# A change to a kernel

A Trainium2 kernel in Tile. Each change is traced through the code before it is run; then its result is given, and at the end why.

## The inputs

From the reference program:

~~~python
D_MODEL = 2048
BATCH = 1
SEQ = 256
DEPTH = 1
D_MIX = D_MODEL
D_SSD = D_MIX // 2
SSD_HEAD_DIM = 64
SSD_HEADS = D_SSD // SSD_HEAD_DIM
SSD_GROUPS = 2
SSD_HEADS_PER_GROUP = SSD_HEADS // SSD_GROUPS
SSD_STATE = 128
SSD_CONV = 5
SSD_CHUNK = 128
SSD_CONV_DIM = D_SSD + 2 * SSD_GROUPS * SSD_STATE
D_POOL = D_MIX - D_SSD
POOL_WINDOWS = (2, 4, 8, 16)
POOL_GROUPS = len(POOL_WINDOWS)
POOL_GROUP_DIM = D_POOL // POOL_GROUPS
D_IN_PROJ = D_SSD + SSD_CONV_DIM + 2 * SSD_HEADS + D_POOL
D_FF = 5632
FFN_CONV = 3
D_PLE = 256
EPS = 1e-6
kernel_name = "hybrid_ssd_pool_convglu_encoder_block"
F32 = jnp.float32
_drawn_inputs = setup_inputs
def setup_inputs(seed: int = 0) -> dict:
    key = jax.random.key(seed)
    ks = jax.random.split(key, 24)
    nrm = lambda k, shape, s: jax.random.normal(k, shape, F32) * s
    gain = lambda k: 1.0 + 0.02 * jax.random.normal(k, (DEPTH, D_MODEL), F32)
    dt0 = jnp.exp(jax.random.uniform(ks[6], (DEPTH, 2, SSD_HEADS), F32,
                                     np.log(1e-3).astype(np.float32), np.log(1e-1).astype(np.float32)))
    dt_bias = dt0 + jnp.log(-jnp.expm1(-dt0))
    return {
        "x": jax.random.normal(ks[0], (BATCH, SEQ, D_MODEL), F32),
        "p": jax.random.normal(ks[1], (DEPTH, BATCH, SEQ, D_PLE), F32),
        "mix_norm_pre": gain(ks[2]),
        "mix_norm_post": gain(ks[3]),
        "w_in": nrm(ks[4], (DEPTH, D_MODEL, D_IN_PROJ), D_MODEL ** -0.5),
        "ssd_conv_w": nrm(ks[5], (DEPTH, SSD_CONV, SSD_CONV_DIM), SSD_CONV ** -0.5),
        "ssd_conv_b": nrm(ks[7], (DEPTH, SSD_CONV_DIM), 0.02),
        "ssd_dt_bias": dt_bias,
        "ssd_a_log": jnp.log(jax.random.uniform(ks[8], (DEPTH, 2, SSD_HEADS), F32, 1.0, 16.0)),
        "ssd_d": 1.0 + 0.1 * jax.random.normal(ks[9], (DEPTH, SSD_HEADS), F32),
        "ssd_norm": 1.0 + 0.02 * jax.random.normal(ks[10], (DEPTH, D_SSD), F32),
        "pool_w": nrm(ks[11], (DEPTH, POOL_GROUPS, POOL_GROUP_DIM, POOL_GROUP_DIM), POOL_GROUP_DIM ** -0.5),
        "pool_scale": 1.0 + 0.1 * jax.random.normal(ks[12], (DEPTH, D_POOL), F32),
        "w_out": nrm(ks[13], (DEPTH, D_MIX, D_MODEL), D_MIX ** -0.5),
        "ffn_norm_pre": gain(ks[14]),
        "ffn_norm_post": gain(ks[15]),
        "w_ffn_up": nrm(ks[16], (DEPTH, D_MODEL, 2 * D_FF), D_MODEL ** -0.5),
        "ffn_conv_w": nrm(ks[17], (DEPTH, FFN_CONV, D_FF), FFN_CONV ** -0.5),
        "ffn_conv_b": nrm(ks[18], (DEPTH, D_FF), 0.02),
        "w_ffn_down": nrm(ks[19], (DEPTH, D_FF, D_MODEL), D_FF ** -0.5),
        "ple_norm_pre": gain(ks[20]),
        "w_ple_gate": nrm(ks[21], (DEPTH, D_MODEL, D_MODEL), D_MODEL ** -0.5),
        "w_ple": nrm(ks[22], (DEPTH, D_PLE, D_MODEL), D_PLE ** -0.5),
        "ple_norm_post": gain(ks[23]),
    }
def setup_inputs(seed=0):
    import zlib
    import numpy as np
    out = dict(_drawn_inputs(seed))
    spreads = {}
    factors = {'mix_norm_pre': 2.885,
     'mix_norm_post': 4.029,
     'ssd_conv_b': 3.502,
     'ssd_norm': 5.457,
     'ffn_norm_pre': 3.78,
     'ffn_norm_post': 18.029,
     'ffn_conv_b': 5.53,
     'ple_norm_pre': 32.761,
     'ple_norm_post': 91.025,
     'ssd_d': 25.444}
    for name, (base, spread) in spreads.items():
        noise = np.random.default_rng([zlib.crc32(name.encode()), seed]).standard_normal(out[name].shape)
        drawn = base * np.exp(spread * noise) if base else spread * noise
        out[name] = __import__('jax').numpy.asarray(drawn.astype(out[name].dtype))
    for name, factor in factors.items():
        out[name] = (out[name] * factor).astype(out[name].dtype)
    return out
~~~

## The kernel

This version passes the check below. Parts that the changes do not touch are left out, as marked.

~~~python
from contextlib import ExitStack, contextmanager, nullcontext
import numpy as np
import concourse.bacc as bacc
import concourse.bass as bass
import concourse.tile as tile
from concourse import mybir
from concourse.bass_utils import run_bass_kernel_spmd
from concourse.masks import make_identity
F32 = mybir.dt.float32
F32R = mybir.dt.float32r
AF = mybir.ActivationFunctionType
ALU = mybir.AluOpType
ORDERED = (mybir.EngineType.Activation, mybir.EngineType.DVE, mybir.EngineType.SP)
P = 128
L = 256
D = 2048
NK = D // P
DSSD = 1024
H = 16
# ... lines 20 to 31 left out
V_MIX, V_SCW, V_SCB, V_SN, V_PS, V_FN = 0, 16, 76, 88, 96, 104
V_FCW, V_PN, V_FCB, V_N = 120, 252, 268, 312
def pool_matrix():
    m = np.zeros((len(WINDOWS), L, L), np.float32)
    for gi, k in enumerate(WINDOWS):
        for t in range(L):
            lo, hi = max(t - k // 2, 0), min(t + (k - k // 2), L)
# ... lines 39 to 41 left out
def build(nc, a, out):
    x = a["x"][0]
    w_dtu, w_xbc, w_z, w_out, w_up = a["w_dtu"], a["w_xbc"], a["w_z"], a["w_out_"], a["w_up"]
    w_down, w_gate, w_ple = a["w_down"], a["w_gate"], a["w_ple_"]
    out = out[0]
    with tile.TileContext(nc) as tc, \
            tc.tile_pool(name="const", bufs=1) as cp, \
            tc.tile_pool(name="weights", bufs=1) as wp, \
            tc.tile_pool(name="pages", bufs=1) as gp, \
            tc.tile_pool(name="small", bufs=1) as sp, \
            tc.tile_pool(name="dram", bufs=1, space=bass.MemoryType.DRAM) as dp, \
            ExitStack() as early, \
            tc.tile_pool(name="pmain", bufs=6, space=bass.MemoryType.PSUM) as pm, \
            tc.tile_pool(name="pmisc", bufs=2, space=bass.MemoryType.PSUM) as pc:
        def ins(r):
            return getattr(r, "ins", r)
        def page(name, dtype=F32):
            return gp.tile([P, 2048], dtype, tag="pg", bufs=13, name=name)
        def mid(name, dtype=F32):
            return gp.tile([P, 1024], dtype, tag="mid", bufs=3, name=name)
        def tiny(name, n=2):
            return sp.tile([P, n], F32, tag="tiny", bufs=40, name=name)
        def main(name):
            return [pm.tile([P, 512], F32, tag="main", name=f"{name}_{i}") for i in range(2)]
        def misc(name):
            return pc.tile([P, 512], F32, tag="misc", name=name)
        def mm(o, lhsT, rhs, start, stop):
            last["pe"] = ins(nc.tensor.matmul(o, lhsT, rhs, start=start, stop=stop, skip_group_check=True))
        ep = early.enter_context(tc.tile_pool(name="early", bufs=1))
# ... lines 71 to 74 left out
        r0 = wp.tile([P, 2048], F32, tag="raw", bufs=3, name="dtur0")
# ... lines 76 to 79 left out
        acc, acc2 = [main(f"dtu{t}") for t in range(2)], main("dtu2")
# ... lines 81 to 87 left out
        def load(dst, src, ahead=False):
# ... lines 89 to 100 left out
        def vec(i):
            return xt[0][:, i:i + 1] if i < V_SCW else vt[:, i - V_SCW:i - V_SCW + 1]
        spare, ready = {}, {}
# ... lines 104 to 106 left out
        def split(name, src, nel, cuts=()):
            if name in ready:
                return ready.pop(name)
            if name in spare:
                hi, lo = spare.pop(name)
            else:
                hi, lo = weight_pair(name)
            for c0, c1 in zip((0, *cuts), (*cuts, nel)):
                s = slice(c0, c1)
                if (name, c0) != ("dtu0", 0):
                    last["act"] = ins(nc.scalar.copy(hi[:, s], src[:, s]))
                last["dve"] = ins(nc.vector.tensor_sub(lo[:, s], src[:, s], hi[:, s].bitcast(F32)))
            return hi, lo
        def raw(name, src=None):
            r = wp.tile([P, 2048], F32, tag="raw", bufs=3, name=name)
            if src is not None:
                last["dma"] = load(r, src, not name.startswith(IN_ORDER))
            return r
        class Panel:
            def __init__(self, name, nk=NK):
                self.hi = [page(f"{name}h{i}", F32R) for i in range(0, nk, 8)]
                self.lo = [page(f"{name}l{i}", F32R) for i in range(0, nk, 8)]
            def __call__(self, k):
                s = slice((k % 8) * L, (k % 8 + 1) * L)
                return self.hi[k // 8][:, s], self.lo[k // 8][:, s]
        class Pairs:
            def __init__(self, name):
                self.pages = [page(f"{name}{i}", F32R) for i in range(0, NK, 4)]
# ... lines 135 to 139 left out
        def put(dst, src, scale):
            hi, lo = dst
            return (ins(nc.scalar.activation(hi, src, AF.Identity, scale=scale)),
                    ins(nc.vector.scalar_tensor_tensor(lo, src, scale, hi.bitcast(F32),
                                                       op0=ALU.mult, op1=ALU.subtract)))
        LOW_LAST = (0, 2), (1,)
        IN_ORDER = ('dn1',)
        work = []
        chain = {}
        @contextmanager
        def in_order():
            block = nc.cur_bb.bb.instructions
            seen = {i.name for i in block}
            yield
            for i in block:
                if i.name in seen or i.engine not in ORDERED:
                    continue
                if i.engine in chain:
                    tc.add_manual_dep(i, chain[i.engine].name,
                                      mybir.DependencyInfo(mybir.DependencyClass.NoSync, mybir.DependencyReason.DATA),
                                      reason="in_order")
                chain[i.engine] = i
        def aside():
            for job in (work.pop(0) if work else ()):
                job()
        def columns(acc):
            c = 0
            for o in acc:
                yield o, c
                c += o.shape[-1]
        def block_sums(name, w, c0, k, held):
            pg = []
            def fetch():
                r = page(f"{name}b{c0}_{k}")
                pg.append(r)
                load(r, w[c0 // 1024, k // 2])
            def add():
                add_blocks(pg[0])
                if held:
                    sums_[name, c0, k] = pg[0], True
            def store():
                if not held:
                    t = dp.tile([P, 2048], F32, tag=f"{name}s{c0}_{k}", bufs=1, name=f"{name}s{c0}_{k}")
                    nc.gpsimd.dma_start(t, pg[0])
                    sums_[name, c0, k] = t, False
            return fetch, add, store
        early_raw = {}
        def early_fetch(c, k):
            early_raw[c, k] = page(f"wob{c}_{k}")
# ... lines 189 to 204 stand in the diff
                last["dma"] = load(r[:, 512:], w[c0 // 1024, k0 // 2][:, 512:], not name.startswith(IN_ORDER))
                t, held = sums_[stage, c0, k0]
                if not held:
                    t = lp.tile([P, 2048], F32, tag="own", bufs=1, name=f"{name}t") if name == "gt18" else page(f"{name}t")
                    last["dma"] = load(t, sums_[stage, c0, k0][0], not name.startswith((*IN_ORDER, "gt18")))
            else:
                r = t = raw(f"{name}r", w[c0 // 1024, k0 // 2])
                if stage in APART:
                    t = page(f"{name}t")
                    add_blocks(r, t)
            b11 = split(f"{name}a", r[:, 512:1024], 512)
            b2 = split(f"{name}b", r[:, 1024:], 1024)
            if r is t:
                add_blocks(r)
            t42 = split(f"{name}d", t[:, 1024:], 1024)
            t31 = split(f"{name}c", t[:, :1024], 1024)
            for x, (wh, wl), c, o, own in (
                    ("a11", b11, 0, alt[0], True), ("a12", b2, 0, acc[0][0], False), ("a22", t42, 0, acc[1][0], False),
                    ("s4", b2, 512, acc[0][1], False), ("s2", t42, 512, alt[3], True), ("s1", t31, 512, alt[1], True),
                    ("s3", t31, 0, alt[2], True)):
                xh, xl = a_[x]
                for q, (xx, ww) in enumerate(((xh, wh), (xh, wl), (xl, wh))):
                    mm(o, xx, ww[:, c:c + 512], own and start and q == 0, own and stop and q == 2)
        def combine(name, acc, alt, cut):
            m = [mid(f"{name}v{i}") for i in range(2)]
            p1, s16, s165, s167 = (m[i // 2][:, i % 2 * 512:(i % 2 + 1) * 512] for i in range(4))
            add, sub = nc.vector.tensor_add, nc.vector.tensor_sub
            nc.scalar.copy(p1, alt[0])
            sub(s16, p1, alt[3])
            add(acc[0][0], acc[0][0], p1)
            add(s165, alt[1], s16)
            sub(acc[0][1], acc[0][1], s165)
            add(s167, alt[2], s16)
            add(acc[1][0], acc[1][0], s167)
            add(s165, alt[2], s165)
# ... lines 240 to 245 left out
        def token_major(name, w, c0, ks, get, acc, tail=1, fast=(), alt=None, sums=None, at=()):
            group, held, nu = [], [], len(ks) // 2
            for u in range(nu):
                if u in at:
                    at[u]()
                k0 = ks[2 * u]
                if u in fast:
                    if u == fast[0]:
                        alt = alt + [misc(f"{name}s{i}") for i in (2, 3)]
                    seven_products(f"{name}{k0}", name[:2], w, k0, c0, sums(k0), acc, alt, u == fast[0], u == fast[-1])
                    continue
                r = None if f"{name}{k0}_0" in ready else raw(f"{name}r{k0}", w[c0 // 1024, k0 // 2])
                for j in range(2):
                    group.append((k0 + j, *split(f"{name}{k0}_{j}", r and r[:, j * 1024:(j + 1) * 1024], 1024)))
                if fast and fast[0] < u < fast[-1]:
                    with tc.issue_after(last["act"]):
                        get(k0)
                if u < nu - tail or tail == 1:
                    order = [(t, o, g, q) for t in range(2) for o in columns(acc[t]) for g in group for q in range(3)] \
                        if u == nu - 1 or u - 1 in fast[-1:] else \
                        [(t, o, g, q) for g in group for t in range(2) for q in range(3) for o in columns(acc[t])]
                else:
                    order = [(0, o, g, q) for o in columns(acc[0]) for g in group for q in range(3)]
                    held.extend(group)
                    if u == nu - 1:
                        order += [(1, o, g, q) for o in columns(acc[1]) for g in held for q in range(3)]
                for t, (o, c), (k, wh, wl), q in order:
                    xh, xl = (v[:, t * P:(t + 1) * P] for v in get(k))
                    xx, ww = ((xh, wh), (xh, wl), (xl, wh))[q]
                    c = (c + 512 * (k + 1)) % 1024
                    mm(o, xx, ww[:, c:c + o.shape[-1]], k == ks[0] and q == 0, k == ks[-1] and q == 2)
                if u - 1 in fast[-1:]:
                    combine(name, acc, alt, tail > 1)
                group = []
                aside()
            if nu in at:
                at[nu]()
        def feature_pairs(n, part, get, acc):
            wh, wl = part
            for kk in range(4):
                k = 4 * n + kk
                for f in range(2):
                    s = slice(kk * 256 + f * P, kk * 256 + (f + 1) * P)
                    mm(acc[f], wh[:, s], get.both(k), k == 0, False)
                    mm(acc[f][:, L:], wl[:, s], get(k)[0], False, k == NK - 1)
        def total(o, acc):
            for f in range(2):
                nc.scalar.copy(o[:, f * L:(f + 1) * L], acc[f][:, L:])
                nc.vector.tensor_add(o[:, f * L:(f + 1) * L], o[:, f * L:(f + 1) * L], acc[f][:, :L])
        def rms(name, parts, scale, n=1):
            base = EPS
            for i, q in enumerate(parts):
                m = tiny(f"{name}m{i}", n)
                nc.gpsimd.tensor_scalar(m, q, scale, base, op0=ALU.mult, op1=ALU.add)
# ... lines 300 to 303 left out
        def panel_part(name, pan, src, vcol, k0, k1):
            first = None
            for k in range(k0, k1, 2):
                ps = misc(f"{name}t{k}")
                for j in range(2):
                    for t in range(2):
                        nc.tensor.transpose(ps[:, (2 * j + t) * P:(2 * j + t + 1) * P],
                                            src[t][:, (k + j) * P:(k + j + 1) * P], ident)
                for j in range(2):
                    done = put(pan(k + j), ps[:, j * L:(j + 1) * L], vec(vcol + k + j))
                    first = first or done
            return first
        def row_rstd(name, src):
            r = []
            for t in range(2):
                q = tiny(f"{name}q{t}", 1)
                junk = page(f"{name}j{t}")
                nc.scalar.activation(junk, src[t], AF.Square, accum_out=q)
                r.append(rms(f"{name}{t}", [q], 1.0 / D))
            return r
        def along_tokens(name, r):
            rb = sp.tile([P, L], F32, tag="rb", bufs=1, name=name)
            ps = misc(f"{name}p")
            for t in range(2):
                w = mid(f"{name}w{t}")
                nc.vector.tensor_copy(w[:, :P], r[t][:, 0:1].to_broadcast([P, P]))
# ... lines 330 to 347 stand in the diff
                done = put(hn(k), x_part(k), vec(V_MIX + k))
            return done
        spare["dtu0"] = weight_pair("dtu0")
        turned = ins(nc.vector.tensor_copy(spare["dtu0"][0][:, :352], r0[:, :352]))
        with tc.issue_after(turned):
            front = x_panel(0, 1)
        for u in range(0, NK, 2):
            r = [wp.tile([P, 2048], F32, tag="raw", bufs=3, name=f"dtur{u}") if u else r0, page(f"dtur{u + 1}")]
            for j in range(2):
                k = u + j
                if k == 0:
                    last["dma"] = load(r[0][:, 704:1056], w_dtu[0][:, 704:1056])
                    xload(1, 2)
                    x_panel(1, 2)
                    continue
                for c0, c1 in ((0, 704), (704, 1056)) if k == 1 else ((0, 1056),):
                    last["dma"] = load(r[j][:, c0:c1], w_dtu[k][:, c0:c1])
# ... lines 365 to 368 left out
                elif k == 4:
                    load(vt, a["columns"][:, :V_N - V_SCW])
                elif k == 6:
                    load(small, a["columns"][:, V_N - V_SCW:])
            if u:
                x_panel(u, u + 2)
            for j in range(2):
                k = u + j
                with tc.issue_after(front[0]), tc.issue_after(front[1]):
                    wh, wl = split(f"dtu{k}", r[j][:, :1056], 1056, ((352, 704), (704,), (352,))[k] if k < 3 else ())
                if k == 8:
                    half = last["act"], last["dve"]
                def part(t, q, ns=range(3)):
                    xh, xl = (v[:, t * P:(t + 1) * P] for v in hn(k))
                    xx, ww = ((xh, wh), (xh, wl), (xl, wh))[q]
                    for n in ns:
                        o = acc2[t][:, :352] if n == 2 else acc[t][n][:, :352]
                        mm(o, xx, ww[:, n * 352:(n + 1) * 352], k == 0 and q == 0, k == NK - 1 and q == 1)
                for a_ in ([(t, q, (n,)) for n in range(3) for q in (0, 2, 1) for t in range(2)] if k == 0 else
                           [(t, q, (n,)) for qs in LOW_LAST for n in range(3) for q in qs for t in range(2)] if k < 3 else
                           [(t, q) for t in range(2) for q in (0, 2, 1)] if k > NK - 3 else
                           [(t, q) for qs in LOW_LAST for t in range(2) for q in qs]):
                    part(*a_)
        with tc.issue_after(half[0]), tc.issue_after(half[1]):
            xs_ = [page(f"x{t}") for t in range(2)]
# ... lines 394 to 396 left out
            seg_w = page("seg_w", F32R)
            nc.scalar.activation(seg_w[64:], xs_[0][64:], AF.Copy, scale=0.0)
            seg_w = seg_w.rearrange("p (a q s) -> p a q s", a=4, q=4)
            seg_x = page("seg_x", F32R)
            nc.scalar.activation(seg_x[64:], xs_[0][64:], AF.Copy, scale=0.0)
            seg_x = seg_x.rearrange("p (a i l) -> p a i l", a=4, i=4)
            for a_ in range(4):
                nc.scalar.activation(seg_w[:32, a_], four[:32].unsqueeze(2).to_broadcast([32, 4, P]), AF.Copy,
                                     scale=-1.0)
                nc.scalar.copy(seg_x[32:64, a_], among[32:].unsqueeze(2).to_broadcast([32, 4, P]))
            aneg = ep.tile([P, 32], F32, name="aneg")
            nc.scalar.activation(aneg, alog, AF.Exp)
            nc.gpsimd.tensor_scalar(aneg, aneg, -1.0, None, op0=ALU.mult)
            pt = page("pt")[:, :512].rearrange("p (k t) -> p k t", k=2)
# ... lines 411 to 413 left out
            nc.scalar.copy(pth, pt)
            nc.vector.tensor_sub(ptl, pt, pth.bitcast(F32))
        pmat = page("pmat")
        load(pmat, a["pool_matrix"])
        poolw = page("poolw")
        load(poolw, a["pool_w_"])
        dt = ep.tile([P, 2, 32], F32, name="dt")
        ut = page("u")
        for t in range(2):
            nc.vector.scalar_tensor_tensor(dt[:, t, :], acc[t][0][:, :32], rx[t], dtb, op0=ALU.mult, op1=ALU.add)
            nc.scalar.activation(ut[:, t * 1024:t * 1024 + 320], acc[t][0][:, 32:352], AF.Identity, scale=rx[t])
            nc.vector.tensor_scalar(ut[:, t * 1024 + 320:t * 1024 + 672], acc[t][1][:, :352], rx[t], None,
                                    op0=ALU.mult)
            nc.scalar.activation(ut[:, t * 1024 + 672:(t + 1) * 1024], acc2[t][:, :352], AF.Identity, scale=rx[t])
        rxb = along_tokens("rxb", rx)
        dtf = dt.rearrange("p t h -> p (t h)")
        e1, e2, e3 = (ep.tile([P, 64], F32, name=f"sp{i}") for i in range(3))
        nc.vector.tensor_scalar(e1, dtf, -1.0, None, op0=ALU.mult)
        nc.vector.tensor_tensor(e1, e1, dtf, op=ALU.min)
        nc.scalar.activation(e1, e1, AF.Exp)
        nc.vector.tensor_scalar(e2, e1, 2.0, None, op0=ALU.add)
        nc.vector.reciprocal(e2, e2)
        nc.vector.tensor_mul(e1, e1, e2)
        nc.vector.tensor_mul(e2, e1, e1)
        nc.vector.tensor_scalar(e3, e2, 1.0 / 15.0, None, op0=ALU.mult)
        for c in (13, 11, 9, 7, 5, 3):
            nc.vector.scalar_tensor_tensor(e3, e3, 1.0 / c, e2, op0=ALU.add, op1=ALU.mult)
        nc.vector.scalar_tensor_tensor(e3, e3, 1.0, e1, op0=ALU.add, op1=ALU.mult)
        nc.vector.tensor_scalar(e3, e3, 2.0, None, op0=ALU.mult)
        nc.vector.scalar_tensor_tensor(dtf, dtf, 0.0, e3, op0=ALU.max, op1=ALU.add)
        da = ep.tile([P, 2, 32], F32, name="da")
        da4 = ep.tile([P, 2, 2, 4, H], F32, name="da4")
        nc.vector.tensor_tensor(da, dt, aneg.unsqueeze(1).to_broadcast([P, 2, 32]), op=ALU.mult)
        for d in range(2):
            nc.vector.tensor_scalar(da4[:, :, d], da[:, :, d * H:(d + 1) * H].unsqueeze(2).to_broadcast([P, 2, 4, H]),
                                    1.0 - 2.0 * d, None, op0=ALU.mult)
        dec = ep.tile([P, 4, H], F32, name="dec")
        def decays():
# ... lines 452 to 518 stand in the diff
                for d in range(2):
# ... lines 520 to 559 stand in the diff
            return ap_.rearrange("p (h c) -> p h c", h=n)
        def far(t):
            xd[t] = page(f"xd{t}")[:, :1024]
            nc.vector.tensor_tensor(by_head(xd[t]), by_head(xs[:, t * 1024:(t + 1) * 1024]),
                                    dec[:, t, :].unsqueeze(2).to_broadcast([P, H, 64]), op=ALU.mult)
        def skip(t):
            nc.vector.tensor_tensor(by_head(y[:, t * 1024:(t + 1) * 1024]), by_head(xs[:, t * 1024:(t + 1) * 1024]),
                                    dsk.unsqueeze(2).to_broadcast([P, H, 64]), op=ALU.mult)
        def mix(t, g):
            c0 = t * 1024 + g * 512
            s = 1 - t
# ... lines 571 to 629 stand in the diff
            nc.gpsimd.tensor_scalar(rz[t][:, 0:1], rx[t], 0.5, None, op0=ALU.mult)
            nc.gpsimd.tensor_mul(rz[t][:, 1:2], rz[t][:, 0:1], rz[t][:, 0:1])
            nc.gpsimd.tensor_scalar(rz[t][:, 1:2], rz[t][:, 1:2], 2.0 / DSSD, None, op0=ALU.mult)
            zs = zt[:, t * 1024:(t + 1) * 1024]
            ys = y[:, t * 1024:(t + 1) * 1024]
            ss = tiny(f"ss{t}")
            for g in range(2):
                yg = ys[:, g * 512:(g + 1) * 512]
                zg = zs[:, g * 512:(g + 1) * 512]
                nc.scalar.activation(zg, zacc[t][g], AF.Tanh, scale=rz[t][:, 0:1])
                nc.vector.scalar_tensor_tensor(zg, zg, 1.0, zacc[t][g], op0=ALU.add, op1=ALU.mult)
                nc.vector.tensor_mul(yg, yg, zg)
                nc.scalar.activation(zg, yg, AF.Square, accum_out=ss[:, g:g + 1])
            r = rms(f"yn{t}", [ss], rz[t][:, 1:2], n=2)
            nc.gpsimd.tensor_scalar(r, r, rz[t][:, 0:1], None, op0=ALU.mult)
            for g in range(2):
# ... lines 646 to 651 stand in the diff
                for t in range(2):
                    nc.tensor.transpose(ps[:, (2 * j + t) * P:(2 * j + t + 1) * P],
# ... lines 654 to 660 stand in the diff
            return g
        def pair_sums(name, s, o, a11, a21, a12, a22):
            s1, s2, s3, s4 = (s[:, i * P:(i + 1) * P] for i in range(4))
            nc.vector.tensor_sub(s1, a22, a21)
            nc.vector.tensor_sub(s3, a11, a21)
            nc.vector.tensor_add(s2, s1, a11)
            nc.vector.tensor_sub(s4, a12, s2)
            nc.scalar.copy(o[:, :512], s[:, :512])
            nc.vector.tensor_sub(o[:, 512:], s[:, :512], o[:, :512].bitcast(F32))
            return sums_in(o)
        def sums_in(o):
            return {f"s{i + 1}": (o[:, i * P:(i + 1) * P], o[:, 512 + i * P:512 + (i + 1) * P]) for i in range(4)}
        class Sums:
            def __init__(self, name, pan):
                self.name, self.pan, self.pages, self.got = name, pan, [], {}
            def __call__(self, k):
                if k not in self.got:
                    n = len(self.got)
                    if n % 2 == 0:
                        self.pages.append(page(f"{self.name}p{k}", F32R))
                    s = mid(f"{self.name}s{k}")
                    c = slice((k % 8) * L, (k % 8 + 2) * L)
                    v = s[:, 512:]
                    nc.vector.tensor_add(v, self.pan.hi[k // 8][:, c].bitcast(F32), self.pan.lo[k // 8][:, c].bitcast(F32))
# ... lines 685 to 689 left out
        def sublayer(name, w, ks, get, gain, h, vnext, panel=Panel, fast=((), ()), sums=None, at=(), row=None, then=()):
            mg = []
            sq = [[], []]
            for half in range(2):
                alt = main(f"{name}s{half}") if fast[half] and half == 0 else []
                acc = [main(f"{name}a{half}{t}") for t in range(2)]
                if fast[half]:
                    alt += main(f"{name}s{half}") if half else []
                token_major(f"{name}{half}", w, half * 1024, ks[half], get, acc, 1, fast[half], alt, sums, at if half else ())
                mg.append(page(f"{name}m{half}"))
                for t in range(2):
                    for n in range(2):
                        q = tiny(f"{name}q{t}{half}{n}", 1)
                        m = mg[half][:, t * 1024 + n * 512:t * 1024 + (n + 1) * 512]
                        junk = sp.tile([P, 512], F32, tag="junk", bufs=1, name=f"{name}j{t}{half}{n}")
                        c = slice(half * 1024 + n * 512, half * 1024 + (n + 1) * 512)
                        b = acc[t][n]
                        if row:
                            nc.scalar.activation(junk, b, AF.Square, scale=row[t], accum_out=q)
                            nc.vector.scalar_tensor_tensor(m, b, row[t], gain[:, c], op0=ALU.mult, op1=ALU.mult)
# ... lines 710 to 712 left out
                        sq[t].append(q)
            r = [rms(f"{name}{t}", sq[t], 1.0 / D) for t in range(2)]
            pan = panel(f"{name}x")
            for c in range(4):
                s = slice(c * 512, (c + 1) * 512)
# ... lines 718 to 735 left out
        lp = early.enter_context(tc.tile_pool(name="late", bufs=1))
# ... lines 737 to 743 left out
        def norms_row():
            rb = sp.tile([P, L], F32, tag="rb", bufs=1, name="rfb")
            ps = misc("rfbp")
# ... lines 747 to 759 left out
        for t in range(2):
            h_kept.append(dp.tile([P, D], F32, tag=f"h{t}", bufs=1, name=f"h_kept{t}"))
# ... lines 762 to 772 left out
        for i, w_ in enumerate(which[2:] + which[:2]):
            fetch, add, store = block_sums(*w_, i >= len(which) - 2)
# ... lines 775 to 792 left out
        def own_place(k):
            n = OWN.index(k)
            if n < 3:
                if n == 2:
                    return lp.tile([P, 1024], F32R, name=f"hd{k}")
                if n == 0:
                    own_pages.append(lp.tile([P, 2048], F32R, tag="own", bufs=1, name="hd"))
# ... lines 800 to 805 left out
        def hid_sums_jobs(k):
            o = []
            def make():
                o.append(lp.tile([P, 1024], F32R, tag="hs", bufs=2, name=f"he{k}"))
# ... lines 810 to 821 left out
        parts, slab = [], {}
# ... lines 823 to 852 left out
        def value_out(s, i, acc):
            if s % 2 == i == 0:
                hid.append(page(f"hid{s // 2}"))
            c0 = (s % 2) * 1024 + i * 512
# ... lines 857 to 975 left out
        for half in range(2):
# ... lines 977 to 1035 left out
        "w_xbc": tiles(w_in[:, DSSD:c_dt], 8, 256),
# ... lines 1037 to 1078 left out
~~~

## The check

Each version is built for the chip and then run in the instruction-level simulator with its race detector on. The run must end, and the outputs must be finite and agree with the reference within bounds. A version can fail by a data race, a semaphore race, a deadlock, NaN or inf, wrong values, a read of memory that it has not written, or a refusal by the build. The simulator fills memory that was never written with NaN and refuses most reads of bytes that still belong to an earlier tile. Tile gives a tile its slot at its first write; tiles of one tag take their slots in the order in which the code first writes them, while other ready work may be reordered; a deadlock over slots is found when the kernel is built.

## Change 1, to the kernel above

~~~diff
--- before.py
+++ after.py
@@ -189,16 +189,21 @@
             load(early_raw[c, k], w_out[c, k // 2])
         def early_add(c, k):
             r = early_raw.pop((c, k))
-            add_blocks(r)
+            yield from block_adds(r)
             t = dp.tile([P, 2048], F32, tag=f"wos{c}_{k}", bufs=1, name=f"wos{c}_{k}")
             nc.gpsimd.dma_start(t, r)
             sums_["wo", c * 1024, k] = t, False
         APART = ("dn",)
-        def add_blocks(r, t=None):
+        def block_adds(r, t=None):
             v = r.rearrange("p (b c) -> p b c", b=4)
             s = v if t is None else t.rearrange("p (b c) -> p b c", b=4)
-            for i, a, b in ((1, v, 0), (0, v, 3), (3, s, 1), (2, s, 3)):
+            for n, (i, a, b) in enumerate(((1, v, 0), (0, v, 3), (3, s, 1), (2, s, 3))):
                 nc.vector.tensor_add(s[:, i], v[:, i], a[:, b])
+                if n == 1:
+                    yield
+        def add_blocks(r, t=None):
+            for _ in block_adds(r, t):
+                pass
         def seven_products(name, stage, w, k0, c0, a_, acc, alt, start, stop):
             if (stage, c0, k0) in sums_:
                 r = raw(f"{name}r")
@@ -330,18 +335,6 @@
                 mm(ps[:, t * P:(t + 1) * P], w[:, :P], ident, True, True)
             nc.vector.tensor_copy(rb, ps[:, :L])
             return rb
-        def conv(o, sc, taps, wcol, wstep, bcol):
-            half = taps // 2
-            for f in range(2):
-                o_, i = (v[:, f * L:(f + 1) * L] for v in (o, sc))
-                nc.scalar.activation(o_, i, AF.Identity, bias=vec(bcol + f), scale=vec(wcol + half * wstep + f))
-                for j in range(taps):
-                    d = j - half
-                    if d == 0:
-                        continue
-                    lo, hi = max(0, -d), L - max(0, d)
-                    nc.vector.scalar_tensor_tensor(o_[:, lo:hi], i[:, lo + d:hi + d], vec(wcol + j * wstep + f),
-                                                   o_[:, lo:hi], op0=ALU.mult, op1=ALU.add)
         hn = Pairs("hn")
         def x_panel(k0, k1):
             for k in range(k0, k1):
@@ -452,67 +445,93 @@
             dps = misc("dps")
             for i, (m, t, d) in enumerate(((2, 0, 0), (3, 1, 1), (0, 1, 0), (1, 0, 1))):
                 mm(dps[:, i * H:(i + 1) * H], mask[:, m, :], da[:, t, d * H:(d + 1) * H], True, True)
+            yield
             nc.scalar.activation(dec.rearrange("p a h -> p (a h)"), dps[:, :64], AF.Exp)
             for d in range(2):
                 nc.gpsimd.tensor_mul(dec[:, d, :], dec[:, d, :], dt[:, d, d * H:(d + 1) * H])
-        ee = [page(f"E{t}") for t in range(2)]
         def seg_sums():
             cps = misc("cps")
             for a_ in range(4):
                 mm(cps[:64, a_ * P:(a_ + 1) * P], da4[:, a_ // 2, a_ % 2].rearrange("p r h -> p (r h)"),
                    mask[:, 3 * (a_ % 2), :], True, True)
+            yield
             hi, c = page("seg_h", F32R)[:64, :512], page("seg_c")[:64, :512]
             nc.scalar.copy(hi, cps[:64, :])
+            yield
             nc.vector.scalar_tensor_tensor(c, hi.bitcast(F32), low, cps[:64, :], op0=ALU.mult, op1=ALU.add)
+            yield
             c4 = c.rearrange("p (a l) -> p a l", a=4)
             for i in range(4):
                 nc.scalar.activation(seg_x[:32, :, i, :], c4[:32], AF.Copy, scale=among[:32, i:i + 1])
+            yield
             for i in range(4):
                 nc.scalar.activation(seg_w[32:64, :, i, :], c4[32:], AF.Copy, scale=four[32:, i:i + 1])
+        ee = {}
         def seg(i):
             t, q = divmod(i, 4)
-            ps = [misc(f"seg{i}{d}") for d in range(2)]
+            if q == 0:
+                ee[t] = page(f"E{t}")
+            ps = main(f"seg{i}")
             for d in range(2):
                 mm(ps[d], seg_w[:, 2 * t + d, q], seg_x[:, 2 * t + d].rearrange("p i l -> p (i l)"), True, True)
+            yield
             e = ee[t][:, q * 512:(q + 1) * 512]
             nc.scalar.copy(e, ps[0])
+            yield
             nc.vector.tensor_tensor(e, ps[1], e, op=ALU.min)
+            yield
             nc.scalar.activation(e, e, AF.Exp)
         cat = Panel.__new__(Panel)
-        cat.hi, cat.lo = [None, page("cath1", F32R)], [None, page("catl1", F32R)]
-        mixh, mixl = page("mixh", F32R), page("mixl", F32R)
-        pw = {}
+        cat.hi, cat.lo = [None, None], [None, None]
+        mixes, pw = [], {}
         def pool_mix(g):
+            if g == 0:
+                mixes.extend((page("mixh", F32R), page("mixl", F32R)))
+            mixh, mixl = mixes
             ps = misc(f"mx{g}")
             for c in range(2):
                 for s, (t0, t1) in enumerate(((0, P + 8), (P - 8, L))):
                     mm(ps[:, c * L + t0:c * L + t1],
                        ut[:, s * 1024 + g * 256 + c * P:s * 1024 + g * 256 + (c + 1) * P],
                        pmat[:, (2 * g + s) * L + t0:(2 * g + s) * L + t1], s == 0, s == 1)
+            yield
             c = slice(g * 512, (g + 1) * 512)
             nc.scalar.copy(mixh[:, c], ps)
+            yield
             nc.vector.tensor_sub(mixl[:, c], ps, mixh[:, c].bitcast(F32))
         def pool_map(g):
-            ps = misc(f"pw{g}")
+            if g == 0:
+                cat.hi[1], cat.lo[1] = page("cath1", F32R), page("catl1", F32R)
             o, w = mid(f"pwp{g}", F32R), poolw[:, g * 512:(g + 1) * 512]
             pw[g] = o[:, :512], o[:, 512:]
             nc.scalar.copy(pw[g][0], w)
+            yield
             nc.vector.tensor_sub(pw[g][1], w, pw[g][0].bitcast(F32))
+            yield
+            ps = misc(f"pw{g}")
             for d in range(2):
                 for c in range(2):
                     wh, wl = (v[:, c * 256 + d * P:c * 256 + (d + 1) * P] for v in pw[g])
-                    xh, xl = (v[:, (2 * g + c) * L:(2 * g + c + 1) * L] for v in (mixh, mixl))
+                    xh, xl = (v[:, (2 * g + c) * L:(2 * g + c + 1) * L] for v in mixes)
                     for q, (ww, xx) in enumerate(((wh, xh), (wh, xl), (wl, xh))):
                         mm(ps[:, d * L:(d + 1) * L], ww, xx, d == 0 and c == 0 and q == 0, c == 1 and q == 2)
-            for d in range(2):
-                put(cat(8 + 2 * g + d), ps[:, d * L:(d + 1) * L], vec(V_PS + 2 * g + d))
+            yield
+            parts = [(cat(8 + 2 * g + d), ps[:, d * L:(d + 1) * L], vec(V_PS + 2 * g + d)) for d in range(2)]
+            for (hi, lo), o, v in parts:
+                nc.scalar.activation(hi, o, AF.Identity, scale=v)
+            yield
+            for (hi, lo), o, v in parts:
+                nc.vector.scalar_tensor_tensor(lo, o, v, hi.bitcast(F32), op0=ALU.mult, op1=ALU.subtract)
         cbm = page("cbm")[:, :1536].rearrange("p (m g s l) -> p m g s l", m=3, g=2, s=2)
         xs = page("xs")
-        def cb(cv, g):
+        conved = {}
+        def cb(g):
+            cv = conved[2]
             ps = misc(f"cb{g}")
             for s in range(2):
                 mm(ps[:, s * L:(s + 1) * L], cv[:, g * L + s * P:g * L + (s + 1) * P],
                    cv[:, (2 + g) * L:(3 + g) * L], True, True)
+            yield
             for s in range(2):
                 dg = ps[:, s * L + s * P:s * L + (s + 1) * P]
                 og = ps[:, s * L + (1 - s) * P:s * L + (2 - s) * P]
@@ -520,40 +539,60 @@
                     nc.vector.scalar_tensor_tensor(cbm[:, d, g, s, :], dg, 0.25, mask[:, d, :],
                                                    op0=ALU.mult, op1=ALU.mult)
                 nc.scalar.activation(cbm[:, 2, g, s, :], og, AF.Copy, scale=0.25)
-        def xs_turn(cv, slab):
+        def xs_turn(slab):
+            cv, pss = conved[slab], []
             for t in range(2):
                 ps = misc(f"xt{slab}{t}")
+                pss.append(ps)
                 for f in range(4):
                     nc.tensor.transpose(ps[:, f * P:(f + 1) * P], cv[:, f * L + t * P:f * L + (t + 1) * P], ident)
+            yield
+            for t, ps in enumerate(pss):
                 nc.scalar.activation(xs[:, t * 1024 + slab * 512:t * 1024 + (slab + 1) * 512], ps, AF.Copy, scale=0.5)
-        def xbc(slab):
-            cv = mid(f"cv{slab}")
-            for i in range(2):
-                acc = main(f"xbc{slab}{i}")
-                for u in range(2):
-                    r = raw(f"xb{slab}{i}r{u}", w_xbc[2 * slab + i, u])
-                    for j in range(2):
-                        part = split(f"xb{slab}{i}{u}_{j}", r[:, j * 1024:(j + 1) * 1024], 1024)
-                        feature_pairs(2 * u + j, part, hn, acc)
-                    aside()
-                sc = ep.tile([P, 512], F32, tag="xr", bufs=2, name=f"xr{slab}{i}")
-                total(sc, acc)
-                v = sc.rearrange("p (f t) -> p f t", f=2)
-                nc.vector.tensor_tensor(v, v, rxb.unsqueeze(1).to_broadcast([P, 2, L]), op=ALU.mult)
-                o = cv[:, i * 512:(i + 1) * 512]
-                conv(o, sc, 5, V_SCW + 4 * slab + 2 * i, 12, V_SCB + 4 * slab + 2 * i)
-                nc.scalar.activation(sc, o, AF.Tanh, scale=0.5)
-                nc.vector.scalar_tensor_tensor(o, sc, 1.0, o, op0=ALU.add, op1=ALU.mult)
-            return cv
+        def half_slab_out(slab, i, acc):
+            if i == 0:
+                conved[slab] = mid(f"cv{slab}")
+            sc = ep.tile([P, 512], F32, tag="xr", bufs=2, name=f"xr{slab}{i}")
+            out = conved[slab][:, i * 512:(i + 1) * 512]
+            w0 = V_SCW + 4 * slab + 2 * i
+            for f in range(2):
+                nc.scalar.copy(sc[:, f * L:(f + 1) * L], acc[f][:, L:])
+            yield
+            for f in range(2):
+                s = slice(f * L, (f + 1) * L)
+                nc.vector.tensor_add(sc[:, s], sc[:, s], acc[f][:, :L])
+            v = sc.rearrange("p (f t) -> p f t", f=2)
+            nc.vector.tensor_tensor(v, v, rxb.unsqueeze(1).to_broadcast([P, 2, L]), op=ALU.mult)
+            yield
+            for f in range(2):
+                s = slice(f * L, (f + 1) * L)
+                nc.scalar.activation(out[:, s], sc[:, s], AF.Identity, bias=vec(V_SCB + 4 * slab + 2 * i + f),
+                                     scale=vec(w0 + 24 + f))
+            yield
+            for f in range(2):
+                o, x_ = (v[:, f * L:(f + 1) * L] for v in (out, sc))
+                for j in (0, 1, 3, 4):
+                    d = j - 2
+                    lo, hi = max(0, -d), L - max(0, d)
+                    nc.vector.scalar_tensor_tensor(o[:, lo:hi], x_[:, lo + d:hi + d], vec(w0 + 12 * j + f),
+                                                   o[:, lo:hi], op0=ALU.mult, op1=ALU.add)
+                yield
+            nc.scalar.activation(sc, out, AF.Tanh, scale=0.5)
+            yield
+            nc.vector.scalar_tensor_tensor(out, sc, 1.0, out, op0=ALU.add, op1=ALU.mult)
         def weigh(t, g):
             w = mid(f"w{t}{g}")
             for h in range(8):
                 nc.scalar.activation(w[:, h * P:(h + 1) * P], cbm[:, 1, g, t, :], AF.Identity,
                                      scale=dt[:, t, H + 8 * g + h:H + 8 * g + h + 1])
+            yield
             for h in range(8):
                 nc.vector.scalar_tensor_tensor(w[:, h * P:(h + 1) * P], cbm[:, 0, g, t, :],
                                                dt[:, t, 8 * g + h:8 * g + h + 1], w[:, h * P:(h + 1) * P],
                                                op0=ALU.mult, op1=ALU.add)
+                if h == 3:
+                    yield
+            yield
             es = ee[t][:, g * 1024:(g + 1) * 1024]
             nc.vector.tensor_mul(es, es, w)
         def by_head(ap_, n=H):
@@ -571,59 +610,88 @@
             po = misc(f"yo{t}{g}")
             with tc.issue_after(last["pe"]):
                 mm(po, cbm[:, 2, g, s, :], xd[s][:, g * 512:(g + 1) * 512], True, True)
-            tm = mid(f"ym{t}{g}")[:, :512]
-            nc.vector.tensor_tensor(by_head(tm, 8), by_head(po, 8),
-                                    dec[:, 2 + s, 8 * g:8 * g + 8].unsqueeze(2).to_broadcast([P, 8, 64]), op=ALU.mult)
-            nc.vector.tensor_add(y[:, c0:c0 + 512], y[:, c0:c0 + 512], tm)
             pd = misc(f"yd{t}{g}")
             for h in range(8):
                 mm(pd[:, h * 64:(h + 1) * 64], ee[t][:, (8 * g + h) * P:(8 * g + h + 1) * P],
                    xs[:, c0 + h * 64:c0 + (h + 1) * 64], True, True)
+            yield
+            tm = mid(f"ym{t}{g}")[:, :512]
+            nc.vector.tensor_tensor(by_head(tm, 8), by_head(po, 8),
+                                    dec[:, 2 + s, 8 * g:8 * g + 8].unsqueeze(2).to_broadcast([P, 8, 64]), op=ALU.mult)
             nc.vector.tensor_add(y[:, c0:c0 + 512], y[:, c0:c0 + 512], pd)
-        def job(f, *args):
-            return lambda: f(*args)
+            nc.vector.tensor_add(y[:, c0:c0 + 512], y[:, c0:c0 + 512], tm)
         xd = {}
-        work.extend([
-            [],
-            [job(pool_mix, 0), job(pool_mix, 1)],
-            [job(pool_mix, 2), job(pool_mix, 3), job(decays), job(seg_sums)],
-            [],
-        ])
-        work[0].append(job(early_fetch, 0, 0))
-        work[2].append(job(early_add, 0, 0))
-        work[1].append(job(early_fetch, 0, 2))
-        work[3].append(job(early_add, 0, 2))
-        bc = xbc(2)
-        work.extend([
-            [job(seg, 0), job(seg, 1), job(pool_map, 0), job(pool_map, 1)],
-            [job(cb, bc, 0), job(cb, bc, 1), job(seg, 2), job(seg, 3)],
-            [job(seg, 4), job(weigh, 0, 0), job(pool_map, 2)],
-            [job(seg, 5), job(pool_map, 3)],
-        ])
-        xa = xbc(0)
-        work.extend([
-            [job(seg, 6)],
-            [job(seg, 7), job(weigh, 0, 1)],
-            [job(xs_turn, xa, 0)],
-            [],
-        ])
-        xb = xbc(1)
         y = page("y")
-        work.extend([
-            [],
-            [],
-            [job(weigh, 1, 0)],
-            [job(xs_turn, xb, 1), job(weigh, 1, 1)],
-            [job(far, 1), job(skip, 0), job(far, 0), job(skip, 1)],
-            [job(mix, 0, 0)],
-            [job(mix, 0, 1), job(mix, 1, 0)],
-            [job(mix, 1, 1)],
-        ])
-        work[4].append(job(early_fetch, 1, 2))
-        work[6].append(job(early_add, 1, 2))
-        zacc = [main(f"z{t}") for t in range(2)]
-        token_major("z", w_z, 0, list(range(NK)), hn, zacc)
-        assert not work
+        begin = {
+            0: [lambda: early_fetch(0, 0)],
+            1: [lambda: pool_mix(0)],
+            2: [lambda: pool_mix(1)],
+            4: [lambda: pool_mix(2)],
+            5: [lambda: pool_mix(3), lambda: early_add(0, 0)],
+            6: [decays],
+            7: [seg_sums],
+            11: [lambda: seg(0)], 12: [lambda: cb(0), lambda: cb(1)], 13: [lambda: seg(1)], 15: [lambda: seg(2)],
+            14: [lambda: weigh(0, 0)],
+            16: [lambda: seg(4)], 17: [lambda: seg(3), lambda: pool_map(0)], 18: [lambda: seg(5), lambda: pool_map(1)],
+            19: [lambda: seg(6)], 20: [lambda: seg(7), lambda: weigh(0, 1), lambda: pool_map(2)], 21: [lambda: xs_turn(0)],
+            22: [lambda: pool_map(3), lambda: early_fetch(0, 2)],
+            24: [lambda: weigh(1, 0)], 25: [lambda: weigh(1, 1), lambda: early_add(0, 2)], 26: [lambda: xs_turn(1)],
+            27: [lambda: far(1), lambda: far(0)], 28: [lambda: skip(0), lambda: skip(1), lambda: mix(0, 0)],
+            29: [lambda: mix(0, 1)], 30: [lambda: mix(1, 0)], 31: [lambda: mix(1, 1), lambda: early_fetch(1, 0)],
+        }
+        going = []
+        def go_on():
+            for g in list(going):
+                if next(g, g) is g:
+                    going.remove(g)
+        def start(n):
+            for f in begin.pop(n, ()):
+                g = f()
+                if hasattr(g, "__next__") and next(g, g) is not g:
+                    going.append(g)
+        pieces = [(f"xb{s}{i}{u}", w_xbc[2 * s + i, u], j) for s in (2, 0, 1) for i in range(2) for u in range(2) for j in range(2)]
+        pieces += [(f"z{2 * u}", w_z[0, u], j) for u in range(NK // 2) for j in range(2)]
+        fetched = {}
+        def next_piece():
+            if not pieces:
+                return
+            name, src, j = pieces.pop(0)
+            if j == 0:
+                fetched["raw"] = raw(f"{name}r", src)
+            ready[f"{name}_{j}"] = split(f"{name}_{j}", fetched["raw"][:, j * 1024:(j + 1) * 1024], 1024)
+        def z_step(n):
+            go_on()
+            next_piece()
+            go_on()
+            next_piece()
+            start(n)
+        zacc = []
+        with in_order():
+            for _ in range(5):
+                next_piece()
+            for n in range(24):
+                slab, i, q = (2, 0, 1)[n // 8], n // 4 % 2, n % 4
+                if q == 0:
+                    acc = main(f"xbc{slab}{i}")
+                feature_pairs(q, ready.pop(f"xb{slab}{i}{q // 2}_{q % 2}"), hn, acc)
+                if q == 3:
+                    done = half_slab_out(slab, i, acc)
+                    next(done)
+                    go_on()
+                    next(done)
+                    next_piece()
+                    next(done)
+                    going.append(done)
+                else:
+                    go_on()
+                    next_piece()
+                start(n)
+            work.extend([lambda n=n: z_step(n)] for n in range(24, 32))
+            zacc.extend(main(f"z{t}") for t in range(2))
+            token_major("z", w_z, 0, list(range(NK)), hn, zacc)
+            while going:
+                go_on()
+        assert not (work or pieces or begin or ready)
         zt = page("zt")
         rz = [tiny(f"rz{t}", 3) for t in range(2)]
         for t in range(2):
@@ -646,6 +714,8 @@
                 yg = ys[:, g * 512:(g + 1) * 512]
                 nc.vector.tensor_scalar(yg, yg, r[:, g:g + 1], None, op0=ALU.mult)
         cat.hi[0], cat.lo[0] = page("cath0", F32R), page("catl0", F32R)
+        def job(f, *args):
+            return lambda: f(*args)
         def y_turn(k):
             ps = misc(f"yt{k}")
             for j in range(2):
@@ -654,7 +724,7 @@
                                         y[:, t * 1024 + (k + j) * P:t * 1024 + (k + j + 1) * P], ident)
             for j in range(2):
                 put(cat(k + j), ps[:, j * L:(j + 1) * L], vec(V_SN + k + j))
-        work.extend([[], [job(y_turn, 0)], [job(y_turn, 2), job(y_turn, 4)], [job(y_turn, 6)]])
+        work.extend([[lambda: list(early_add(1, 0))], [job(y_turn, 0)], [job(y_turn, 2), job(y_turn, 4)], [job(y_turn, 6)]])
         def gload(name, src):
             g = cp.tile([P, D], F32, tag="gain", name=name)
             load(g, src.partition_broadcast(P))
~~~

### Trace

1. The diff, hunk by hunk.
   - `block_adds` becomes a generator over the page adds, with a yield after the second. `add_blocks` drains it, and `early_add` uses `yield from`.
   - `conv` is removed, and its arithmetic moves into `half_slab_out`.
   - `decays`, `seg_sums`, `seg`, `pool_mix`, `pool_map`, `cb`, `xs_turn`, `weigh` and `mix` become generators. They touch tags "pg" (13), "mid" (3) and "misc" (2 banks). `seg` moves to "main" (6 banks).
   - `xbc` and its work lists give way to `begin`, `going`, `pieces` and `z_step`, all under `in_order()`.
   - `early_fetch(1, 2)` becomes (1, 0), with its add moved into the first later work entry. `job` is moved.

2. What does `in_order` impose? For each new instruction on Activation, DVE or SP it calls `tc.add_manual_dep(i, chain[i.engine].name, ...)`. Those three streams are therefore fixed in code order. PE is not in `ORDERED`, so its work may be reordered, but the tiles of one tag are still first written in code order. An ACT write that lacks a slot thus holds back every later ACT instruction.

3. Is the piece bookkeeping sound? There are 24 xb pieces and 16 z pieces, 40 in all.
   - Five are made ahead, one more per step for n=0..23 gives 29, and then two come per `z_step`.
   - At u=0 `z0_0` to `z4_0` are ready. At u=2 `z4_1` exists from `z_step(24)`. All 40 exist during `z_step(29)`, before u=6.
   - The eight asides of `token_major` pop the eight work entries, and every `begin` key from 0 to 31 is met by a `start`. The final assertion holds as far as this block fills those containers.
   - Five pairs stand at once. The body of `weight_pair` is left out, so its slot count stays open.

4. Do the data arrive in order?
   - `seg_sums` starts at 7. It writes `seg_x[:32]` at go_on 10 and `seg_w[32:64]` at 11, and `seg(0)` starts after that.
   - The half started at n=7 ends at go_on 11, before `cb` at 12. `cbm` is written at 13, before `weigh(0, 0)` at 14.
   - `seg(3)` ends at 20 and the multiply of `weigh(0, 1)` is at 23.
   - The conv of slab 1 ends at the second go_on of 25, and `xs_turn(1)` starts at 26. Its ACT copy comes before `far` at 27. `skip` writes `y` before `mix` adds to it.
   - The taps 0, 1, 3, 4 with `w0 + 12 * j` and centre `w0 + 24` equal the removed `conv`. No value fault appears.

5. "main": at S20 (the `start` call of step 20) the two accumulators of n=20, one remaining bank of `seg(6)` and two of `seg(7)` make five of six. The four z accumulators come after the last halves are drained. That fits.

6. "pg": before step 0 the visible long-lived pages are hn (4), seg_w, seg_x, pmat, poolw and u.
   - At go_on 20 `cath1` is the thirteenth. `catl1` at 21 takes a page freed by the matmuls of `seg(7)` at S20.
   - At go_on 22 `xs` makes thirteen again. The load of `wob0_2` at S22 must then wait for poolw, whose last reader is the DVE subtraction of `pool_map(3)` at go_on 23.
   - No load issued after it is needed for that subtraction, so this wait by itself can end.

7. "mid", three slots, by hand.
   - `cv2` is written at n=3 and released by `cb` at 12.
   - `cv0` is written at n=11 (third `next(done)`). Its readers end with `xs_turn(0)`, started at 21.
   - `w00` lives from 14 to 17. `pwp0` lives from 17 to its matmuls at go_on 19, and `pwp1` from 18 to go_on 20.
   - `cv1` is first written at n=19, again by the third `next(done)`, and is read by `xs_turn(1)` at 26.
   - S20 runs `seg(7)`, `weigh(0, 1)`, `pool_map(2)`. With `cv0` and `cv1` live, `w01` takes the third slot. Then `nc.scalar.copy(pw[g][0], w)` makes the first write of `pwp2`, a fourth tile.

8. Can a slot come free for that ACT copy?
   - `cv1` is released only by step 26.
   - `w01` is released by the DVE multiply at go_on 23. Before it in the DVE chain stand the `tensor_sub` of `next_piece` at n=21 and the min of `seg(7)` at 22. Each needs an ACT copy that follows the `pwp2` copy in the ACT chain, so `w01` stays held.
   - `cv0` is left. It needs all eight transposes of `xs_turn(0)`, which PE could do early, provided they get both `misc` tiles.

9. "misc", two banks, at that moment.
   - `pool_map(0)` started at 17: matmul at 19, ACT at 20, DVE at 21. Its ACT reads are before S20 and its DVE reads come first in go_on 21, so this bank frees.
   - `pool_map(1)` started at 18: matmul at 20, `nc.scalar.activation(hi, o, ...)` at go_on 21, DVE at 22. This bank frees only after an ACT instruction that is chained behind the `pwp2` copy.
   - The first tile of `xs_turn(0)` takes the free bank, and its own ACT reader is at go_on 22, also behind. The second has no bank. `pw1` precedes both in the tag's order, so they cannot take its place.

10. The cycle closes: the ACT copy into `pwp2` waits for `cv0`; `cv0` waits for the t=1 transposes; these wait for the bank of `pw1`; that bank waits for the ACT activation of `pool_map(1)`; that activation is ordered after the copy into `pwp2`. Does PE freedom break it? No, since what is missing is a bank. The old code had no such ACT chain around these jobs.

11. The remaining places: `early_add(1, 0)` is stored in the first aside of the next product, and a missing `sums_` key would only select the other branch of `seven_products`. `xd`, `y` and the last early page fit within thirteen. New operands read at most one PSUM tensor per DVE instruction, and gpsimd touches only SBUF.

12. Forecast: the slot cycle of steps 7 to 10 rests on printed counts and does not depend on timing. It would be met while the schedule is built, before any value exists. The open slot count of `weight_pair` could only add another deadlock. A deadlock is expected.

Verdict before the run: it deadlocks (chance of passing: 7 in 100).

### Result

The version deadlocked.

~~~text
DeadlockException: Deadlock detected!
Tile pwp2_1363 (needed by I-1364, InstTensorCopy from kernel.py::507) is waiting for a slot of tag 'mid' of pool 'pages' (bufs=3); all of that tag's slots are held by cv0_985, cv1_1271, w01_1354.
Tile xt01_1407 (needed by I-1408, InstMatmult from kernel.py::548) is waiting for a slot of tag 'misc' of pool 'pmisc' (bufs=2); all of that tag's slots are held by pw1_1329, xt00_1402.
Tile z1_0_1496 (needed by I-1504, InstMatmult from kernel.py::69) is waiting for a slot of tag 'main' of pool 'pmain' (bufs=6); all of that tag's slots are held by seg7_0_1350, seg7_1_1351, xbc11_0_1307, xbc11_1_1308, z0_0_1494, z0_1_1495.
If the tiles on a line above must be live at the same time, raise bufs= for their tag or give some of them another tag.
  line 1146, in kernel: build(nc, aps, out)
  line 47, in build: with tile.TileContext(nc) as tc, \
~~~

## Trying a fix

Trace steps 7 to 10 found this cycle: `pwp2` waits while `cv0`, `cv1` and `w01` hold all three "mid" slots, and `xt01` waits behind `pw1` and `xt00`. The repair must delay one mid tile; moving `weigh(0, 1)` keeps poolw's release before the wob0_2 load's dependants.

~~~diff
--- before.py
+++ after.py
@@ -634,6 +634,7 @@
             14: [lambda: weigh(0, 0)],
             16: [lambda: seg(4)], 17: [lambda: seg(3), lambda: pool_map(0)], 18: [lambda: seg(5), lambda: pool_map(1)],
-            19: [lambda: seg(6)], 20: [lambda: seg(7), lambda: weigh(0, 1), lambda: pool_map(2)], 21: [lambda: xs_turn(0)],
+            19: [lambda: seg(6)], 20: [lambda: seg(7), lambda: pool_map(2)], 21: [lambda: xs_turn(0)],
             22: [lambda: pool_map(3), lambda: early_fetch(0, 2)],
+            23: [lambda: weigh(0, 1)],
             24: [lambda: weigh(1, 0)], 25: [lambda: weigh(1, 1), lambda: early_add(0, 2)], 26: [lambda: xs_turn(1)],
             27: [lambda: far(1), lambda: far(0)], 28: [lambda: skip(0), lambda: skip(1), lambda: mix(0, 0)],
~~~

At 20, `pwp2` takes the slot of `pwp1`, read at go_on 20; `pwp3` takes that of `cv0`, and `w01` at 23 that of `pwp2`. `w10` follows `pwp3`, whose matmuls are in the first go_on of 24, and `w11` follows `w01`, multiplied in the first go_on of 25. Never more than three are needed, and `mix(0, 1)` comes at 29. The unseen count of `weight_pair` and later page use could still hide a deadlock; a pass is likely. Chance of passing: 83 in 100.

The patched version passed the check.

The run confirms that moving `weigh(0, 1)` from 20 to 23 lets the build and simulation finish; the patched version was not run on a chip. The patch cures the fault with no added bufs, and gives up only that job's earlier place. "The repair must delay one mid tile" is too strong: the message also offers "raise bufs= for their tag or give some of them another tag". The `weight_pair` count and later page use, left open, caused no failure.

## Why change 1 failed

The rule comes from the stated slot rules and the message: a build deadlocks when every slot of a tag is held by tiles whose release needs the waiter. Here the edge that closes the circle is an order edge of `in_order()`, not a data dependence. Before the change these jobs ran whole from `aside()`, with no such chain on Activation and DVE.

On a chip. The build stops while the instructions are being ordered, so no program exists and nothing reaches a chip.

The trace in hindsight. The forecast was right. Steps 7 to 10 decided it. Recounted and holding: 40 pieces, 39 made by the end of `z_step(28)`, thirteen pages at `cath1` and again at `xs`, five "main" banks at S20. Step 3 left the slot count of `weight_pair` open because its body is left out; the message lists no tile of it among the waiters, and the patched version passed without a change there. The third reported line, `z1_0`, was not forecast. It is a consequence of the same stall, since it was gone with the one job moved. The page wait of step 6 could end, as that step said: the patched version keeps `pool_map(3)` and `early_fetch(0, 2)` at 22.

To carry over. When jobs become interleaved generators under a fixed Activation and DVE order, list per step the live tiles of each small tag. For the first write that exceeds the tag's bufs, follow each holder's release through that order and through the PSUM banks its readers need.
